# A change to a kernel

A Trainium2 kernel in raw Bass. Each change is traced through the code before it is run; then its result is given, and at the end why.

## The inputs

From the reference program:

~~~python
D_MODEL = 1024
BATCH = 1
SEQ = 256
DEPTH = 2
SC_WIDTH = D_MODEL // 2
SC_KERNEL = 3
MLA_HEADS = 8
MLA_NOPE = 64
MLA_ROPE = 32
MLA_V = 64
MLA_Q_RANK = 384
MLA_KV_RANK = 256
ROPE_BASE = 10000.0
Q_BLOCK = 128
IN_COLS = 3 * SC_WIDTH + MLA_Q_RANK + MLA_KV_RANK + MLA_ROPE
MIX_WIDTH = SC_WIDTH + MLA_HEADS * MLA_V
CONF_KERNEL = 31
CONF_WIDTH = D_MODEL
D_FF = 4 * D_MODEL
N_EVEN = (DEPTH + 1) // 2
N_ODD = DEPTH // 2
EPS = 1e-6
DEPTH_2 = 1
HEAD_DIM = 64
ROPE_THETA = 10000.0
NORM_EPS = 1e-6
NEG_INF = -1e30
DIFF_HEADS = 4
DIFF_V_DIM = 2 * HEAD_DIM
DIFF_WIDTH = DIFF_HEADS * DIFF_V_DIM
NSA_HEADS = 8
NSA_KV_GROUPS = 2
NSA_HEADS_PER_GROUP = NSA_HEADS // NSA_KV_GROUPS
NSA_WIDTH = NSA_HEADS * HEAD_DIM
KV_COLS = NSA_KV_GROUPS * HEAD_DIM
CMP_BLOCK = 32
CMP_STRIDE = 16
CMP_HIDDEN = 4 * HEAD_DIM
SLC_BLOCK = 64
SLC_TOPK = 16
WINDOW = 512
NSA_Q_BLOCK = 64
N_BRANCHES = 3
MIX_WIDTH_2 = DIFF_WIDTH + NSA_WIDTH
_drawn_inputs = setup_inputs
def setup_inputs(seed=0):
    out = dict(first_inputs(seed))
    for name, value in second_inputs(seed + 1).items():
        if name != "x":
            out[name + "_2"] = value
    return out
def setup_inputs(seed=0):
    import zlib
    import numpy as np
    out = dict(_drawn_inputs(seed))
    spreads = {}
    factors = {'even_q_norm': 8.0,
     'even_kv_norm': 7.534,
     'odd_b_pw1': 3.904,
     'odd_ln_b': 4.138,
     'lambda_q1_2': 200.0,
     'lambda_q2_2': 8.0,
     'lambda_k2_2': 8.0,
     'diff_subln_2': 3.244,
     'k_cmp_pos_2': 64.0,
     'v_cmp_pos_2': 4.585,
     'ffn_post_norm_2': 3.014,
     'lambda_k1_2': 8.0,
     'k_cmp_w1_2': 5.223,
     'k_cmp_w2_2': 5.025}
    for name, (base, spread) in spreads.items():
        noise = np.random.default_rng([zlib.crc32(name.encode()), seed]).standard_normal(out[name].shape)
        drawn = base * np.exp(spread * noise) if base else spread * noise
        out[name] = jnp.asarray(drawn.astype(out[name].dtype))
    for name, factor in factors.items():
        out[name] = (out[name] * factor).astype(out[name].dtype)
    return out
~~~

## The kernel

This version passes the check below. Parts that the changes do not touch are left out, as marked.

~~~python
from contextlib import ExitStack
import numpy as np
import concourse.bass as bass
from concourse import mybir
F32 = mybir.dt.float32
F32R = mybir.dt.float32r
BF16 = mybir.dt.bfloat16
I32 = mybir.dt.int32
ALU = mybir.AluOpType
ACT = mybir.ActivationFunctionType
AX = mybir.AxisListType.X
ds = bass.ds
P = 128
T = 256
M = T // P
D = 1024
KD = D // P
EPS = 1e-6
NEG = -1e30
SCW = 512
QR, KVR, ROPE = 384, 256, 32
NOPE, VD, NH = 64, 64, 8
QKD = NOPE + ROPE
# ... lines 24 to 27 left out
FFT = 128
# ... lines 29 to 32 left out
HD = 64
# ... lines 34 to 37 left out
PIECE = 2048
RING = 4
FF_RING = 3
C_ID, C_CAUSAL = 0, 128
# ... lines 42 to 52 left out
def shape_constants():
# ... lines 54 to 74 left out
    half = np.arange(1, FFT // 2)
# ... lines 76 to 82 left out
    row = np.arange(P)
    tokens = (row, P + row, np.where(row < 64, P + row, row))
    both = np.arange(FFT) < FFT - 2
# ... lines 86 to 110 left out
W_IN_WIDE = (FIRST["w_in_gate"], FIRST["w_in_conv"], FIRST["w_in_conv"] + 2)
# ... lines 112 to 115 left out
        self.eng, self.sem, self.count, self.turn, self.per = eng, sem, 0, None, 0
    def link(self, ins):
        self.count += 1
        ins.then_inc(self.sem, 1)
        self.eng.wait_ge(self.sem, self.count if self.turn is None else self.turn * self.per + self.count)
    def enter(self, turn, per):
        self.turn, self.per, self.at = turn, per, self.count
# ... lines 123 to 125 left out
        self.turn = None
def two_blocks(nc, a, out):
    with ExitStack() as ctx:
# ... lines 129 to 131 left out
        def S(name):
            if name not in sems:
                sems[name] = ctx.enter_context(nc.semaphore(name))
            return sems[name]
        raw = [sb(f"raw{i}", [P, PIECE]) for i in range(RING)]
        w_hi = [sb(f"w_hi{i}", [P, PIECE], F32R) for i in range(RING)]
        w_lo = [sb(f"w_lo{i}", [P, PIECE], F32R) for i in range(RING)]
        x = sb("x_res", [P, M, D])
        act_hl = sb("act_hl", [P, KD, 2 * T], F32R)
        hl2 = sb("hl2", [P, 5, 2 * T], F32R)
        nrm = sb("nrm", [P, M, D])
# ... lines 143 to 146 left out
        st = sb("st", [P, 192])
        arena = sb("arena", [P, 10752])
        ident = cst[:, C_ID:C_ID + P]
        causal = cst[:, C_CAUSAL:C_CAUSAL + P]
        def AR(at, *dims, p=P, p0=0):
            n = int(np.prod(dims))
            v = arena[p0:p0 + p, at:at + n]
            if len(dims) == 2:
                return v.rearrange("p (a b) -> p a b", a=dims[0])
            if len(dims) == 3:
                return v.rearrange("p (a b c) -> p a b c", a=dims[0], b=dims[1])
            if len(dims) == 4:
                return v.rearrange("p (a b c d) -> p a b c d", a=dims[0], b=dims[1], c=dims[2])
            return v
# ... lines 161 to 164 left out
        gate_b, gate_c = AR(0, 4, T), AR(1024, 4, T)
# ... lines 166 to 168 left out
        lat = AR(4104, M, QR + KVR)
        prob = [AR(at, M, T) for at in (4104, 4616, 1536)]
        probT = [AR(5128 + 512 * i, M, T) for i in range(4)]
        qf, kf = AR(6152, M, NH, QKD), AR(7688, M, NH, QKD)
# ... lines 173 to 175 left out
        rt2 = AR(10504, M, ROPE)
# ... lines 177 to 224 left out
        ssh = st[:, 144:148]
        ssx = st[:, 160:164]
        rs_post, rs_pre = st[:, 150:152], st[:, 152:154]
        eps_next = st[:, 168:170]
        SCALE_LATER = (1, 3)
        junk = AR(0, M, D)
# ... lines 231 to 236 stand in the diff
        ss4, rs4 = st[:, 12:16], st[:, 16:20]
        mv = st[:, 20:24].rearrange("p (m c) -> p m c", m=2)
        bns = st[:, 24:48].rearrange("p (m h c) -> p m h c", m=2, h=2)
        ss8, rs8 = st[:, 48:56], st[:, 56:64]
        nmx = [st[:, 72 + 4 * i:76 + 4 * i] for i in range(2)]
        rsum = [st[:, 80 + 4 * i:84 + 4 * i] for i in range(2)]
        rinv = [st[:, at:at + 4] for at in (88, 92, 64, 68)]
        subln = st[:, 172:173]
        ln_shift = st[:, 173:174]
        Z_GROUPS = ((0, 1), (1, 1), (2, 2), (4, 2), (6, 2))
# ... lines 247 to 258 left out
        ps = ctx.enter_context(nc.psum_tensor("ps", [P, 8, 512], F32))
        ACC, UP = 0, 4
        TURN_BANK = (ACC, ACC, ACC, ACC, UP, ACC)
# ... lines 262 to 264 left out
        def tall_out(bank, m, width=1024):
            return ps[:, bank + 2 * m:bank + 2 * m + 2, :].rearrange("p b n -> p (b n)")[:, 0:width]
        def turned(bank, k0, n):
            v = ps[:, bank:bank + 4, :].rearrange("p b (h t) -> p (b h) t", h=2)
            return v[:, k0:k0 + n, :]
        TILE_STEP = (4, 4)
# ... lines 271 to 273 left out
        def turned_tile(bank, m, j):
            return ps[:, bank + 2 * m + j, :].rearrange("p (k t) -> p k t", k=4)
# ... lines 276 to 296 left out
        piece = {}
# ... lines 298 to 315 left out
        for c, (n0, n) in enumerate(W2C):
            for j in range(4):
                k0, kn, c0, cn = (4 * (j % 2), 4, n0 + 512 * (j // 2), 512) if c == 2 else (2 * j, 2, n0, n)
# ... lines 319 to 337 left out
        def pv(tile, n):
            k, w = piece[n][0:2]
            return tile[slot_of(n)][:, 0:k * w].rearrange("p (k n) -> p k n", k=k)
        with nc.Block() as block:
            @block.sync
            def _(sp):
                def load(n):
                    k, w, srcs = piece[n]
                    if n >= back(n):
                        sp.wait_ge(S("w_split"), n - back(n) + 1)
                    dst = pv(raw, n)
                    for i, src in enumerate(srcs):
                        part = w // len(srcs)
                        sp.dma_start(dst[:, :, i * part:(i + 1) * part], src).then_inc(S(f"landed{slot_of(n)}"), 16)
                def load_gain(s, src):
                    if s >= 4:
                        sp.wait_ge(S("gain_used"), s - 3)
                    sp.dma_start(gain[s % 4][:, :], src.partition_broadcast(P)).then_inc(S(f"gain{s % 4}"), 16)
                gains = [a["sandwich_gains"][i, j, :] for i in range(2) for j in range(4)] + [
                    a["attn_pre_norm_2"][0, :], a["attn_post_norm_2"][0, :],
# ... lines 358 to 364 stand in the diff
                    sp.dma_start(dst, src).then_inc(S(sem), 16)
                small(cst[:, P:C_END], a["shape_constants"][:, P:C_END])
                for name, src in (("ln_g", a["odd_ln_g"][0]), ("ln_b", a["odd_ln_b"][0])):
                    n = src.shape[0] // P
                    small(rows[VC[name]:VC[name] + n, 0, :], src.rearrange("(k p) -> k p", p=P), "rows_in")
# ... lines 370 to 393 left out
                def load_in_loop(n, i, per, src, cols=None):
                    slot = n % RING if per == 4 else (n - FIRST["ffn"]) % FF_RING
                    sp.wait_ge(S("w_split"), i * per + (n - (RING if per == 4 else FF_RING) + 1))
                    dst = raw[slot][:, :].rearrange("p (k n) -> p k n", k=src.shape[1])
                    if cols is not None:
                        dst = dst[:, :, cols[0]:cols[1]]
                    sp.dma_start(dst, src).then_inc(S(f"landed{slot}"), 16)
                def load_conv():
# ... lines 402 to 408 left out
                    sp.wait_ge(S("bias_zero"), 1)
                    for p0 in range(0, P, 32):
                        r = p0 // 32 % 2
                        row = rawb[p0:p0 + 1, :]
# ... lines 413 to 452 left out
                sp.wait_ge(S("w_split"), n - FF_RING + 1)
                sp.dma_start(raw[slot_of(n)][:, :].rearrange("p (k n) -> p k n", k=2),
                             w_down[:, 2 * FF_BLOCKS - 2:2 * FF_BLOCKS, :]).then_inc(S(f"landed{slot_of(n)}"), 16)
                for m in range(M):
                    for h in range(2):
                        sp.wait_ge(S("x_new"), 4 * 5 + 2 * m + h + 1)
                        sp.dma_start(out[0, m * P:(m + 1) * P, 512 * h:512 * h + 512], x[:, m, 512 * h:512 * h + 512])\
                            .then_inc(S("stored"), 16)
                sp.wait_ge(S("stored"), 16 * 2 * M)
            @block.gpsimd
            def _(gp):
                me = Steps(gp, S("pool_step"))
                cursor = [0]
                def hi(n):
                    gp.wait_ge(S(f"landed{slot_of(n)}"), landed_at(n))
                    if n >= back(n):
                        gp.wait_ge(S("pe_piece"), n - back(n) + 1)
                    w = width_of(n)
                    gp.tensor_scalar(w_hi[slot_of(n)][:, 0:w], raw[slot_of(n)][:, 0:w], 1.0, 0.0,
                                     ALU.mult, ALU.add).then_inc(S("w_hi"), 1)
                def hi_until(n):
                    while cursor[0] <= min(n, N_PIECES - 1):
                        hi(cursor[0])
                        cursor[0] += 1
                def hi_in_loop(n, turn, per):
                    each = landed_at(n + per) - landed_at(n)
                    gp.wait_ge(S(f"landed{slot_of(n)}"), turn * each + landed_at(n))
                    gp.wait_ge(S("pe_piece"), turn * per + (n - back(n) + 1))
# ... lines 481 to 491 stand in the diff
                squares = [0]
                def row_rsqrt(dst, sums, m, eps=EPS):
                    squares[0] += 2
                    gp.wait_ge(S("ssq"), squares[0])
                    h = sums[:, 2 * m:2 * m + 1]
                    me.link(gp.tensor_scalar(h, h, sums[:, 2 * m + 1:2 * m + 2], eps, ALU.add, ALU.add))
                    gp.tensor_tensor(dst[:, m:m + 1], h, mhalf[:, 0:1], ALU.pow).then_inc(S("rstd"), 1)
                def next_eps(m):
                    squares[0] += 2
                    gp.wait_ge(S("ssq"), squares[0])
                    h, c = ssx[:, 2 * m:2 * m + 1], rs_pre[:, m:m + 1]
                    me.link(gp.tensor_scalar(h, h, ssx[:, 2 * m + 1:2 * m + 2], EPS, ALU.add, ALU.add))
                    me.link(gp.tensor_tensor(h, h, c, ALU.mult))
                    me.link(gp.tensor_tensor(h, h, c, ALU.mult))
                    me.link(gp.tensor_scalar(eps_next[:, m:m + 1], h, h, EPS, ALU.mult, ALU.mult))
                def boundary(s, last):
# ... lines 508 to 514 stand in the diff
                        row_rsqrt(rs_pre, ssx, 0)
                    gp.wait_ge(S("normed"), all_normed - 2)
                    if s == 4:
                        cursor[0] = last + 3
                        gp.wait_ge(S("w_hi"), cursor[0])
                        hi_until(last + 3)
                        row_rsqrt(rs_post, ssh, 1, eps[1])
                        row_rsqrt(rs_pre, ssx, 1)
                    else:
                        hi_until(last + 2)
                        row_rsqrt(rs_post, ssh, 1, eps[1])
                        if s in SCALE_LATER:
                            next_eps(1)
                        else:
                            row_rsqrt(rs_pre, ssx, 1)
# ... lines 530 to 547 stand in the diff
                        gp.memset(rawb, 0.0).then_inc(S("bias_zero"), 1)
                    with gp.Fori(0, MLP_BLOCKS - 1) as i:
                        for j in range(4):
                            hi_in_loop(n0 + 4 + j, i, 4)
                    cursor[0] = n0 + 4 * MLP_BLOCKS
                    boundary(2 * s + 2, n0 + 4 * MLP_BLOCKS - 1)
                gp.wait_ge(S("w_hi"), cursor[0])
                boundary(1, FIRST["mlp0"] - 1)
                mlp(FIRST["mlp0"], 0)
                gp.wait_ge(S("w_hi"), cursor[0])
                hi_until(FIRST["pw2"] + 3)
                for m in range(M):
                    gp.wait_ge(S("ln_stats"), m + 1)
                    me.link(gp.tensor_scalar(ss[:, m:m + 1], mv[:, m, 1:2], EPS, None, ALU.add))
                    gp.tensor_tensor(rstd[:, m:m + 1], ss[:, m:m + 1], mhalf[:, 0:1], ALU.pow)\
                        .then_inc(S("ln_rstd"), 1)
# ... lines 564 to 570 stand in the diff
                boundary(5, f0 - 1)
                with gp.Fori(0, FF_BLOCKS - 2) as i:
                    for j in range(3):
                        q = f0 + 3 + j
                        base = landed_at(q)
                        each = 32 if (q - f0 - 2) % 3 < 2 else 16
                        gp.wait_ge(S(f"landed{slot_of(q)}"), i * each + base)
                        gp.wait_ge(S("pe_piece"), i * 3 + (q - FF_RING + 1))
                        gp.sem_inc(S("pool_turn"), 1)
                        gp.tensor_scalar(w_hi[slot_of(q)][:, :], raw[slot_of(q)][:, :], 1.0, 0.0,
                                         ALU.mult, ALU.add).then_inc(S("w_hi"), 1)
# ... lines 582 to 586 left out
            def _(dve):
                me = Steps(dve, S("dve_step"))
                link = me.link
                tt, stt, tsc = dve.tensor_tensor, dve.scalar_tensor_tensor, dve.tensor_scalar
                cursor = [0]
                def lo(n, turn=0, per=0):
                    w = width_of(n)
                    dve.wait_ge(S("w_hi"), turn * per + n + 1)
                    tt(w_lo[slot_of(n)][:, 0:w], raw[slot_of(n)][:, 0:w],
                       w_hi[slot_of(n)][:, 0:w].bitcast(F32), ALU.subtract).then_inc(S("w_split"), 1)
                def lo_until(n):
                    while cursor[0] <= min(n, N_PIECES - 1):
                        lo(cursor[0])
                        cursor[0] += 1
                def lo_half(n, half):
# ... lines 602 to 604 left out
                    dve.wait_ge(S("w_hi"), n + 1)
# ... lines 606 to 609 left out
                    else:
                        ins.then_inc(S("w_split"), 1)
                        cursor[0] = n + 1
                def piece_done(n, turn=0, per=0):
                    dve.wait_ge(S("pe_piece"), turn * per + n + 1)
                def act_lo(src, k0, n, count, scale=1.0):
                    dve.wait_ge(S("act_hi"), count)
                    dst, high = act_hl[:, k0:k0 + n, T:2 * T], act_hl[:, k0:k0 + n, 0:T].bitcast(F32)
                    if scale == 1.0:
                        tt(dst, src, high, ALU.subtract).then_inc(S("act_lo"), 1)
                    else:
                        stt(dst, src, scale, high, ALU.mult, ALU.subtract).then_inc(S("act_lo"), 1)
                norms, rsts, outs, ssqs = [0], [0], [0], [0]
                his = [0]
                def next_rstd():
                    rsts[0] += 1
                    dve.wait_ge(S("rstd"), rsts[0])
                half = (slice(0, 512), slice(512, D))
# ... lines 628 to 661 left out
                def pre_tile(m, g):
# ... lines 663 to 666 left out
                    for h in half:
                        stt(nrm[:, m, h], x[:, m, h], rs_pre[:, m:m + 1], gain[g % 4][:, h], ALU.mult, ALU.mult)\
                            .then_inc(S("normed"), 1)
                def post_add_pre(s, m, g):
# ... lines 671 to 674 left out
                    for i, h in enumerate(half):
# ... lines 676 to 678 left out
                        stt(nrm[:, m, h], x[:, m, h], rs_pre[:, m:m + 1], gain[g % 4][:, h], ALU.mult, ALU.mult)\
                            .then_inc(S("normed"), 1)
                def low_tile(m, bank):
                    n = TILE_STEP[m]
                    for k0 in range(0, KD, n):
# ... lines 684 to 686 left out
                        tt(act_hl[:, k, T + m * P:T + (m + 1) * P], turned_part(bank, m, k0, n),
                           act_hl[:, k, m * P:(m + 1) * P].bitcast(F32), ALU.subtract).then_inc(S("act_lo"), 1)
# ... lines 689 to 718 left out
                    norms[0] += 2
                    dve.sem_inc(S("gain_used"), 2)
                def rope(dst, src, cos, sin, ta, tb, half):
                    idx = (slice(None),) * (len(dst.shape) - 1)
                    first, second = idx + (slice(0, half),), idx + (slice(half, 2 * half),)
                    link(tt(ta, src, cos, ALU.mult))
# ... lines 725 to 738 stand in the diff
                    for k in range(k0, k0 + TILE_STEP[m]):
                        ins = stt(act_hl[:, k, T + m * P:T + (m + 1) * P], turned_part(ACC, m, k, 1)[:, 0, :],
# ... lines 741 to 760 stand in the diff
                lo_until(3)
                def wide_sum(b, dst):
                    for j in range(2):
                        dve.wait_ge(S("half_copied"), 2 * b + j + 1)
                        c = slice(2 * j, 2 * j + 2)
                        ins = tt(dst[:, c, :], ps[:, UP + 2 * j:UP + 2 * j + 2, 0:T], ctmp[:, c, :], ALU.add)
                        ins.then_inc(S("wide_read"), 1)
                wide_sum(0, gate_b)
# ... lines 769 to 773 left out
                for i, quarter in enumerate((0.25, 0.0)):
                    turns = rt[:, 2 + i:3 + i, 0:32].rearrange("p o (m f) -> p (o m) f", m=2)
# ... lines 776 to 782 left out
                    tsc(red, red, -3.1415925, None, ALU.max).then_inc(S("angles"), 1)
# ... lines 784 to 789 left out
                stt(rt[:, 6:8, :].rearrange("p a b -> p (a b)"), bc[:, 768:832], 1.0, bc[:, 832:896],
                    ALU.mult, ALU.mult, accum_out=lam4[:, 1:2]).then_inc(S("lam_sums"), 1)
                dve.wait_ge(S("lam_exp"), 1)
                link(tt(lamn[:, :], lam4[:, 3:4], lam4[:, 2:3], ALU.subtract))
                link(tsc(lamn[:, :], lamn[:, :], -LAM_INIT, None, ALU.add))
                link(tsc(subln, subln, 1.0 - LAM_INIT, None, ALU.mult))
                link(dve.tensor_copy(mask_id[:, :], ident))
                dve.tensor_copy(mask_neg[:, :], causal).then_inc(S("mask"), 1)
# ... lines 798 to 803 stand in the diff
                    stt(lat[:, m, QR:QR + KVR], ps[:, ACC + 2 * m + 1, 0:KVR], rs4[:, 2 + m:3 + m],
                        bc[:, QR:QR + KVR], ALU.mult, ALU.mult).then_inc(S("lat_normed"), 1)
# ... lines 806 to 812 stand in the diff
                for i, (k, n) in enumerate(((0, 2), (2, 2), (4, 1))):
                    dve.wait_ge(S("lat_hi"), i + 1)
                    tt(hl2[:, k:k + n, T:2 * T], turned(ACC, k, n), hl2[:, k:k + n, 0:T].bitcast(F32),
                       ALU.subtract).then_inc(S("lat_lo"), 1)
                lo_until(FIRST["w_uq"] + 1)
# ... lines 818 to 823 stand in the diff
                    for m in range(M):
                        src = tall_out(ACC, m, NH * QKD).rearrange("p (h d) -> p h d", h=NH)[:, :, NOPE:QKD]
                        cos, sin = (cs1[:, i, m, :].unsqueeze(1).to_broadcast([P, NH, ROPE]) for i in range(2))
                        ta = AR(4104, NH, ROPE)
                        tb = AR(4360, NH, ROPE)
                        dve.wait_ge(S("q_nope"), m + 1)
                        rope(qf[:, m, :, NOPE:QKD], src, cos, sin, ta, tb, ROPE // 2).then_inc(S("q_rope"), 1)
# ... lines 831 to 857 left out
                def keys_copied(j):
                    dve.wait_ge(S("k_turned"), j + 1)
                    dve.tensor_copy(kT1[0:QKD, 2 * j:2 * j + 2, :],
                                    ps[0:QKD, UP + j, :].rearrange("p (h t) -> p h t", h=2)).then_inc(S("kT"), 1)
                kv_1 = tall_out(UP, 1).rearrange("p (h d) -> p h d", h=NH)
                piece_done(FIRST["w_ukv"])
                dve.tensor_copy(kf[:, 1, :, 0:NOPE], kv_1[:, :, 0:NOPE]).then_inc(S("kv_1"), 1)
                tt(gate_b, gate_b, gate_c, ALU.mult).then_inc(S("ya"), 1)
                keys_copied(0)
                dve.tensor_copy(v1[:, 1, :, :], kv_1[:, :, NOPE:NOPE + VD]).then_inc(S("kv_1"), 1)
# ... lines 868 to 977 left out
                def silu(g):
                    k0, kn = Z_GROUPS[g]
# ... lines 980 to 982 left out
                def z_low(g):
                    k0, kn = Z_GROUPS[g]
# ... lines 985 to 1164 left out
                def silu_gate(i):
                    for j in range(2):
                        dve.wait_ge(S("ff_half"), 2 * i + j + 1)
                        dst = (gsum, usum)[j]
# ... lines 1169 to 1200 left out
            def _(act):
                me = Steps(act, S("act_step"))
# ... lines 1203 to 1215 left out
                turns, outs = [0], [0]
                def hi(n):
                    act.wait_ge(S(f"landed{slot_of(n)}"), landed_at(n))
                    act.wait_ge(S("pe_piece"), n - back(n) + 1)
                    act.wait_ge(S("w_hi"), n)
                    w = width_of(n)
                    f(w_hi[slot_of(n)][:, 0:w], raw[slot_of(n)][:, 0:w], ACT.Copy).then_inc(S("w_hi"), 1)
# ... lines 1223 to 1238 left out
                def high_tile(m, bank):
                    n = TILE_STEP[m]
                    for k0 in range(0, KD, n):
                        turns[0] += 1
                        act.wait_ge(S("turned"), turns[0])
# ... lines 1244 to 1266 left out
                        for n in range(last + 3, min(last + 4, FIRST["ffn"] + 2) + 1):
                            hi(n)
                def high_of_turned(bank, pairs):
                    for j in range(pairs):
                        turns[0] += 1
                        act.wait_ge(S("turned"), turns[0])
# ... lines 1273 to 1294 stand in the diff
                        if b:
                            act.wait_ge(S("wide_read"), 2 * b - 1 + j)
                        f(ctmp[:, 2 * j:2 * j + 2, :], ps[:, UP + 2 * j:UP + 2 * j + 2, T:2 * T], ACT.Copy)\
                            .then_inc(S("half_copied"), 1)
                wide_half(0)
                c = FIRST["w_in_conv"]
# ... lines 1301 to 1305 left out
                    f(cs1[:, i, :, 16 * i:16 * i + 16], red, ACT.Sin).then_inc(S("sines"), 1)
                act.wait_ge(S("lam_sums"), 1)
                act.wait_ge(S("dve_step"), 1)
                f(lam4[:, 2:4], lam4[:, 0:2], ACT.Exp).then_inc(S("lam_exp"), 1)
                hi(c + 2)
# ... lines 1311 to 1318 stand in the diff
                for i, (k, n) in enumerate(((0, 2), (2, 2), (4, 1))):
                    act.wait_ge(S("lat_turned"), i + 1)
                    f(hl2[:, k:k + n, 0:T], turned(ACC, k, n), ACT.Copy).then_inc(S("lat_hi"), 1)
                hi(c + 5)
                hi(c + 6)
# ... lines 1324 to 1326 left out
                for m in range(M):
                    src = tall_out(ACC, m, NH * QKD).rearrange("p (h d) -> p h d", h=NH)[:, :, 0:NOPE]
                    f(qf[:, m, :, 0:NOPE], src, ACT.Copy).then_inc(S("q_nope"), 1)
# ... lines 1330 to 1333 left out
                f(kf[:, 0, :, 0:NOPE], kv_0[:, :, 0:NOPE], ACT.Copy).then_inc(S("kv_0"), 1)
                def queries_copied(j):
                    act.wait_ge(S("q_turned"), j + 1)
                    f(qT[0:QKD, 2 * j:2 * j + 2, :], ps[0:QKD, ACC + j, :].rearrange("p (h t) -> p h t", h=2),
                      ACT.Copy, scale=float(QKD) ** -0.5).then_inc(S("qT"), 1)
                for j in range(3):
                    queries_copied(j)
                def pair_out(h, sem, bank, k0):
                    act.wait_ge(S(sem), h + 1)
                    act_high(ps[:, bank, 0:T].unsqueeze(1), k0, 1)
                def prob_turned(h):
                    act.wait_ge(S("probs_turned"), h + 1)
                    if h >= 4:
                        act.wait_ge(S("pv"), h // 2 - 1)
                    f(probT[h % 4], ps[:, UP + 2 + h % 2, :].rearrange("p (k t) -> p k t", k=2), ACT.Copy)\
                        .then_inc(S("probT"), 1)
                def head_exp(h):
# ... lines 1351 to 1354 left out
                    for m in range(M):
                        ins = f(prob[h % 3][:, m, :], ps[:, b, m * T:(m + 1) * T], ACT.Exp, bias=nmx[b][:, m:m + 1],
                                accum_out=rsum[b][:, m:m + 1])
# ... lines 1358 to 1442 left out
                def z_tanh(g):
                    k0, kn = Z_GROUPS[g]
# ... lines 1445 to 1447 left out
                def z_high(g):
                    k0, kn = Z_GROUPS[g]
# ... lines 1450 to 1497 left out
                for j in range(4):
                    act.wait_ge(S("dqk_turned"), j + 1)
                    f(dqkT[:, 2 * j:2 * j + 2, :], ps[:, UP + j, :].rearrange("p (h t) -> p h t", h=2), ACT.Copy,
                      scale=HD ** -0.5 if j < 2 else 1.0).then_inc(S("dqkT"), 1)
# ... lines 1502 to 1505 left out
                def queries_turned(swap):
                    for j in range(2):
                        act.wait_ge(S("nq_turned"), 2 * swap + j + 1)
                        f((nqT, nqT_swap)[swap][:, 2 * j:2 * j + 2, :], ps[:, ACC + 2 + j, :].rearrange("p (h t) -> p h t", h=2), ACT.Copy,
                          scale=HD ** -0.5).then_inc(S("nqT"), 1)
                def diff_out(u):
                    act.wait_ge(S("att_out"), u + 1)
                    scale = [rinv[u % 4][:, 2 * m:2 * m + 1] for m in range(M)]
                    for m in range(M):
                        f(od[:, 2 * u + m, :], ps[:, UP + 3, m * P:(m + 1) * P], ACT.Copy, scale=scale[m])
                    for m in range(M):
                        ins = f(od_junk[:, m, :], ps[:, UP + 3, m * P:(m + 1) * P], ACT.Square, scale=scale[m],
                                accum_out=ss8[:, 2 * u + m:2 * u + m + 1])
                    ins.then_inc(S("od"), 1)
                HEADS = DH + NH
                def exponentials(u):
# ... lines 1522 to 1525 left out
                    for m, c in enumerate((slice(0, 128), slice(128, 384))):
                        for j in range(2):
                            k = 2 * m + j
                            ins = f(p2[b][:, j, c], ps[:, bank + j, c], ACT.Exp, bias=nmx[b][:, k:k + 1],
                                    accum_out=rsum[b][:, k:k + 1])
# ... lines 1531 to 1617 left out
            def _(pe):
                def mm(o, l, r, start, stop):
                    return pe.matmul(o, l, r, start=start, stop=stop, skip_group_check=True)
                def turn(o, src):
                    return pe.transpose(o, src, ident[0:src.shape[0], 0:src.shape[0]])
                def keep_warm(bank, n):
                    for _ in range(n):
                        mm(ps[:, bank, :], mask_id[:, :], mask_neg[:, :].unsqueeze(1).to_broadcast([P, 4, P]), True, True)
                def arrived(n, turn_=0, per=0):
                    pe.wait_ge(S("w_split"), turn_ * per + n + 1)
                def pv_hl(tile, n):
                    return tile[slot_of(n)][:, :].rearrange("p (k n) -> p k n", k=4)
                def piece_of(tile, n):
                    return tile[slot_of(n)][:, :].rearrange("p (k n) -> p k n", k=8)
                def wide(n, bank, lhs_k0, moving, first, last, k, cols, turn_=0, per=0, read=None, out=False):
                    wh = w_hi[slot_of(n)][:, 0:k * cols].rearrange("p (k n) -> p k n", k=k)
                    wl = w_lo[slot_of(n)][:, 0:k * cols].rearrange("p (k n) -> p k n", k=k)
# ... lines 1635 to 1652 left out
                    ins.then_inc(S("pe_piece"), 1)
                def tall(n, bank, lhs, lhs_k0, first, last, k, cols, turn_=0, per=0, tiles=range(M), free=True, half=None, apart=2, split=512, low_last=False, k_waits=None):
                    if low_last:
                        pe.wait_ge(S("w_hi"), n + 1)
                    else:
                        arrived(n, turn_, per)
                    wh = w_hi[slot_of(n)][:, 0:k * cols].rearrange("p (k n) -> p k n", k=k)
                    wl = w_lo[slot_of(n)][:, 0:k * cols].rearrange("p (k n) -> p k n", k=k)
                    for parts in ((0, 2), (1,)) if low_last else ((0, 1, 2),):
                        if parts == (1,):
                            arrived(n, turn_, per)
                        for kk in range(k):
                            if k_waits:
                                need_lows(k_waits[kk])
                            for m in tiles:
                                h = lhs[:, lhs_k0 + kk, m * P:(m + 1) * P]
                                l = lhs[:, lhs_k0 + kk, T + m * P:T + (m + 1) * P]
                                for part in parts:
                                    lt, w = ((h, wh), (h, wl), (l, wh))[part]
                                    for j, c0 in enumerate(range(0, cols, split)):
                                        if half is not None and j != half:
                                            continue
                                        c1 = min(cols, c0 + split)
                                        ins = mm(ps[:, bank + apart * m + j, 0:c1 - c0], lt, w[:, kk, c0:c1],
                                                 first and kk == 0 and part == 0, last and kk == k - 1 and part == 2)
                    if free:
                        ins.then_inc(S("pe_piece"), 1)
                    return ins
                def tall_by_tile(n, lhs, first=False, waits=None, turn_bank=None):
# ... lines 1682 to 1694 left out
                normed, lows = [0], [0]
                def turn_m(bank, m):
                    for k in range(KD):
                        if k % 4 == 0:
                            normed[0] += 1
                            pe.wait_ge(S("normed"), normed[0])
                        ins = turn(turned_tile(bank, m, k // 4)[:, k % 4, :], nrm[:, m, k * P:(k + 1) * P])
                        if (k + 1) % TILE_STEP[m] == 0:
# ... lines 1703 to 1711 stand in the diff
                            for kk in range(4):
                                ins = mm(ps[:, UP + c, toks], wl[:, kk, c * P:(c + 1) * P],
# ... lines 1714 to 1725 stand in the diff
                                tile_lows(m, 4 * h + kk)
# ... lines 1727 to 1734 stand in the diff
                        low_part(n, slice(0, T), (c,))
                        ins = low_part(n + 1, slice(0, T), (c,))
                        if c == 3:
                            ins.then_inc(S("pe_piece"), 2)
                        if out and c == 1:
                            ins.then_inc(S("front_out"), 1)
                def turn_normed():
                    for k in range(KD):
                        for m in range(M):
                            if k == 0:
                                keep_warm(SPEC + 1, 10 if m == 0 else 4)
                            if m == 0:
                                pe.wait_ge(S("normed"), normed[0] + k // 4 + 1)
# ... lines 1748 to 1754 left out
                            ins = turn(z_bank(k)[:, m * P:(m + 1) * P], nrm[:, m, k * P:(k + 1) * P])
                        ins.then_inc(S("z_turned"), 1)
                    normed[0] += 2
                def need_lows(n):
                    pe.wait_ge(S("act_lo"), n)
                pe.wait_ge(S("blank"), 1)
                keep_warm(UP + 3, 10)
# ... lines 1762 to 1778 stand in the diff
                             read=("wide_read", 2 * b - 1, 2 * b) if h == 0 else None)
                    if b == 1:
                        pe.wait_ge(S("kpe"), 1)
                        for i, (k, kn) in enumerate(((0, 2), (2, 2), (4, 1))):
                            for kk in range(k, k + kn):
                                for m in range(M):
                                    pe.wait_ge(S("lat_normed"), m + 1)
                                    ins = turn(turned(ACC, kk, 1)[:, 0, m * P:(m + 1) * P],
# ... lines 1787 to 1792 left out
                pe.wait_ge(S("wide_read"), 6)
# ... lines 1794 to 1874 left out
                def mlp(n0, s):
# ... lines 1876 to 1898 left out
                    tall_by_tile(n0 + 4 * last + 1, [(hl2, 2), (act_hl, 0), (act_hl, 2)],
                                 waits=[None, ("hid_lo", done + 1), ("hid_lo", done + 2)],
                                 turn_bank=TURN_BANK[2 * s + 2])
# ... lines 1902 to 1906 left out
                def pw_part(n, h, m, bank, parts, by_lows=False, first=False):
                    wh, wl = pv_hl(w_hi, n), pv_hl(w_lo, n)
# ... lines 1909 to 2289 left out
~~~

## The check

Each version is built for the chip and then run in the instruction-level simulator with its race detector on. The run must end, and the outputs must be finite and agree with the reference within bounds. A version can fail by a data race, a semaphore race, a deadlock, NaN or inf, wrong values, a read of memory that it has not written, or a refusal by the build. The simulator fills memory that was never written with NaN and refuses most reads of bytes that still belong to an earlier tile.

## Change 1, to the kernel above

~~~diff
--- before.py
+++ after.py
@@ -231,6 +231,9 @@
         gain_rows = AR(2048, P, p=KD)
         post_1, pre_1 = AR(4608, D), AR(5632, D)
         gain_col = st[:, 176:176 + KD]
+        eps4 = st[:, 184:188]
+        first_row = AR(5432, M, P)
+        first_row_2 = AR(5688, M, P)
         ss = st[:, 0:2]
         rstd = st[:, 2:4]
         mhalf = st[:, 4:12]
@@ -358,7 +361,10 @@
                     a["ffn_pre_norm_2"][0, :], a["ffn_post_norm_2"][0, :]]
                 for m in range(M):
                     sp.dma_start(x[:, m, :], a["x"][0, m * P:(m + 1) * P, :]).then_inc(S(f"x_in{m}"), 16)
-                    load(m)
+                for n in range(2):
+                    for j in range(2):
+                        sp.dma_start(pv(raw, n)[:, 2 * j:2 * j + 2, :], piece[n][2][0][:, 2 * j:2 * j + 2, :])\
+                            .then_inc(S(f"landed{n}" if j else f"front_landed{n}"), 16)
                 for n in range(2, 4):
                     load(n)
                 def small(dst, src, sem="small"):
@@ -481,11 +487,12 @@
                     gp.sem_inc(S("pool_turn"), 1)
                     gp.tensor_scalar(w_hi[slot_of(n)][:, :], raw[slot_of(n)][:, :], 1.0, 0.0,
                                      ALU.mult, ALU.add).then_inc(S("w_hi"), 1)
-                def rsqrt(dst, src, parts, sem):
-                    for c0, c1, scale in parts:
-                        me.link(gp.tensor_scalar(src[:, c0:c1], src[:, c0:c1], scale, EPS, ALU.mult, ALU.add))
-                    n = parts[-1][1]
-                    gp.tensor_tensor(dst[:, 0:n], src[:, 0:n], mhalf[:, 0:n], ALU.pow).then_inc(sem, 1)
+                def hi_half(n, j):
+                    gp.wait_ge(S(f"landed{n}" if j else f"front_landed{n}"), 16)
+                    c = slice(1024 * j, 1024 * j + 1024)
+                    ins = gp.tensor_scalar(w_hi[n][:, c], raw[n][:, c], 1.0, 0.0, ALU.mult, ALU.add)
+                    ins.then_inc(S("w_hi" if j else "front_hi"), 1)
+                    cursor[0] = n + 1
                 gp.memset(mask_id[:, :], 0.0)
                 gp.memset(mask_neg[:, :], 0.0).then_inc(S("blank"), 1)
                 me.link(gp.memset(mhalf, -0.5))
@@ -508,7 +515,7 @@
                     hi_until(last + 1)
                     eps = [eps_next[:, m:m + 1] if s - 1 in SCALE_LATER else EPS for m in range(M)]
                     row_rsqrt(rs_post, ssh, 0, eps[0])
-                    all_normed = 4 + 4 * s + (2 if s >= 3 else 0)
+                    all_normed = 4 * s + (2 if s >= 3 else 0)
                     if s in SCALE_LATER:
                         next_eps(0)
                     else:
@@ -530,18 +537,28 @@
                         cursor[0] = min(last + 4, FIRST["ffn"] + 2) + 1
                         gp.wait_ge(S("w_hi"), cursor[0])
                 def first_rsqrt(m):
-                    gp.wait_ge(S("first_sq"), m + 1)
-                    gp.wait_ge(S("second_sq"), m + 1)
+                    gp.wait_ge(S("first_sq"), 2 * m + 2)
                     h = ssx[:, 2 * m:2 * m + 1]
                     me.link(gp.tensor_scalar(h, h, ssx[:, 2 * m + 1:2 * m + 2], EPS, ALU.add, ALU.add))
                     gp.tensor_tensor(rs_pre[:, m:m + 1], h, mhalf[:, 0:1], ALU.pow).then_inc(S("rstd"), 1)
-                first_rsqrt(0)
-                hi_until(0)
-                first_rsqrt(1)
+                for n in range(2):
+                    for j in range(2):
+                        hi_half(n, j)
+                hi_until(3)
+                for m in range(M):
+                    first_rsqrt(m)
+                means = ssx.rearrange("p (m h) -> p m h", m=M)[:, :, 0].unsqueeze(1).to_broadcast([P, 2, M])
+                me.link(gp.tensor_scalar(eps4.rearrange("p (a m) -> p a m", a=2), means, EPS, None, ALU.mult))
                 hi_until(FIRST["w_in_tall"] + 2)
                 cursor[0] = FIRST["mlp0"]
                 gp.wait_ge(S("lat_ssq"), 4)
-                rsqrt(rs4, ss4, [(0, 2, 1.0 / QR), (2, 4, 1.0 / KVR)], S("lat_rstd"))
+                me.link(gp.tensor_tensor(ss4, ss4, eps4, ALU.add))
+                gp.tensor_tensor(rs4, ss4, mhalf[:, 0:4], ALU.pow).then_inc(S("lat_rstd"), 1)
+                gp.wait_ge(S("first_rows"), 1)
+                for i, (gate, row) in enumerate(((gate_b, first_row), (gate_c, first_row_2))):
+                    gp.wait_ge(S("wide_read"), 2 * i + 2)
+                    factor = row.rearrange("p m t -> p (m t)").unsqueeze(1).to_broadcast([P, 4, T])
+                    gp.tensor_tensor(gate, gate, factor, ALU.mult).then_inc(S("gate_scaled"), 1)
                 def mlp(n0, s):
                     hi_until(n0 + 3)
                     if s == 0:
@@ -564,7 +581,8 @@
                 boundary(3, FIRST["mlp1"] - 1)
                 mlp(FIRST["mlp1"], 1)
                 gp.wait_ge(S("od"), DH)
-                rsqrt(rs8, ss8, [(0, 8, 1.0 / P)], S("diff_rstd"))
+                me.link(gp.tensor_scalar(ss8, ss8, 1.0 / P, EPS, ALU.mult, ALU.add))
+                gp.tensor_tensor(rs8, ss8, mhalf, ALU.pow).then_inc(S("diff_rstd"), 1)
                 cursor[0] = FIRST["w_out_2"] + 4
                 gp.wait_ge(S("w_hi"), cursor[0])
                 f0 = FIRST["ffn"]
@@ -725,14 +743,13 @@
                     link(tt(tb[first], src[second], sin[first], ALU.mult))
                     link(tt(tb[second], src[first], sin[second], ALU.mult))
                     return tt(dst, ta, tb, ALU.add)
-                def first_square(m):
-                    dve.wait_ge(S(f"x_in{m}"), 16)
-                    stt(junk[:, m, 512:D], x[:, m, 512:D], 1.0 / D, x[:, m, 512:D], ALU.mult, ALU.mult,
-                        accum_out=ssx[:, 2 * m + 1:2 * m + 2]).then_inc(S("second_sq"), 1)
-                def first_norm(m):
-                    next_rstd()
-                    for h in half:
-                        tsc(nrm[:, m, h], x[:, m, h], rs_pre[:, m:m + 1], None, ALU.mult).then_inc(S("normed"), 1)
+                def first_lo_half(n, j):
+                    dve.wait_ge(S("w_hi" if j else "front_hi"), n + 1)
+                    c = slice(1024 * j, 1024 * j + 1024)
+                    ins = tt(w_lo[n][:, c], raw[n][:, c], w_hi[n][:, c].bitcast(F32), ALU.subtract)
+                    if j:
+                        ins.then_inc(S("w_split"), 1)
+                    cursor[0] = n + 1
                 def first_low(m, k0):
                     his[0] += 1
                     dve.wait_ge(S("act_hi"), his[0])
@@ -741,20 +758,20 @@
                                   gain_col[:, k:k + 1], act_hl[:, k, m * P:(m + 1) * P].bitcast(F32),
                                   ALU.mult, ALU.subtract)
                     ins.then_inc(S("act_lo"), 1)
-                first_square(0)
                 dve.wait_ge(S("gain_turned"), 1)
                 dve.tensor_copy(gain_col, ps[:, UP + 2, 0:KD]).then_inc(S("gain_col"), 1)
                 dve.wait_ge(S("gain_col"), 1)
-                first_norm(0)
-                first_square(1)
-                first_low(0, 0)
-                first_norm(1)
-                first_low(0, 4)
-                first_low(1, 0)
-                first_low(1, 4)
-                lo_until(1)
+                for m in range(M):
+                    first_low(m, 0)
+                first_lo_half(0, 0)
+                first_lo_half(0, 1)
+                for m in range(M):
+                    first_low(m, 4)
+                first_lo_half(1, 0)
+                first_lo_half(1, 1)
                 norms[0] = 1
                 dve.sem_inc(S("gain_used"), 1)
+                lo_until(2)
                 dve.wait_ge(S("cols"), 1)
                 dve.tensor_copy(col[:, 0, 0:VROWS], ps[:, ACC + 3, 0:VROWS]).then_inc(S("cols_read"), 1)
                 dve.wait_ge(S("cols_read"), 1)
@@ -798,6 +815,7 @@
                 link(dve.memset(cx[:, :, 0:1], 0.0))
                 link(dve.memset(cx[:, :, T + 1:T + 2], 0.0))
                 lo_until(FIRST["w_in_conv"] + 1)
+                dve.wait_ge(S("first_rows"), 1)
                 dve.wait_ge(S("lat_rstd"), 1)
                 for m in range(M):
                     stt(lat[:, m, 0:QR], ps[:, ACC + 2 * m, 0:QR], rs4[:, m:m + 1], bc[:, 0:QR], ALU.mult, ALU.mult)
@@ -806,7 +824,9 @@
                 kr = ps[:, ACC:ACC + 4, :].rearrange("p (m b) n -> p m b n", m=2)[:, :, 1, KVR:KVR + ROPE]
                 link(rope(rt2, kr, cs1[:, 0], cs1[:, 1], rt[:, 0:2, :], rt[:, 2:4, :], ROPE // 2))
                 for m in range(M):
-                    ins = dve.tensor_copy(kf[:, m, :, NOPE:QKD], rt2[:, m, :].unsqueeze(1).to_broadcast([P, NH, ROPE]))
+                    next_rstd()
+                    ins = tsc(kf[:, m, :, NOPE:QKD], rt2[:, m, :].unsqueeze(1).to_broadcast([P, NH, ROPE]),
+                              rs_pre[:, m:m + 1], None, ALU.mult)
                 ins.then_inc(S("kpe"), 1)
                 lo_until(FIRST["w_in_conv"] + 2)
                 wide_sum(1, gate_c)
@@ -818,6 +838,7 @@
                 lo_until(FIRST["w_ukv"])
                 wide_sum(2, cx[:, :, 1:T + 1])
                 dve.wait_ge(S("wide_read"), 6)
+                dve.wait_ge(S("gate_scaled"), 2)
                 link(tt(cx[:, :, 1:T + 1], cx[:, :, 1:T + 1], gate_c, ALU.mult))
                 def rope_queries():
                     piece_done(FIRST["w_uq"] + 1)
@@ -1273,22 +1294,23 @@
                         act_high(turned(bank, 2 * j, 2), 2 * j, 2)
                 def first_square(m):
                     act.wait_ge(S(f"x_in{m}"), 16)
-                    f(junk[:, m, 0:512], x[:, m, 0:512], ACT.Square, scale=1.0 / D ** 0.5, accum_out=ssx[:, 2 * m:2 * m + 1])\
-                        .then_inc(S("first_sq"), 1)
+                    for h in range(2):
+                        c = slice(512 * h, 512 * h + 512)
+                        f(junk[:, m, c], x[:, m, c], ACT.Square, scale=1.0 / D ** 0.5,
+                          accum_out=ssx[:, 2 * m + h:2 * m + h + 1]).then_inc(S("first_sq"), 1)
                 def first_high(m, k0):
-                    turns[0] += 1
-                    act.wait_ge(S("turned"), turns[0])
-                    for k in range(k0, k0 + TILE_STEP[m]):
+                    act.wait_ge(S("turned"), 2 * m + k0 // 4 + 1)
+                    for k in range(k0, k0 + 4):
                         ins = f(act_hl[:, k, m * P:(m + 1) * P], turned_part(ACC, m, k, 1)[:, 0, :], ACT.Copy,
                                 scale=gain_col[:, k:k + 1])
                     ins.then_inc(S("act_hi"), 1)
-                first_square(0)
                 act.wait_ge(S("gain_col"), 1)
-                first_high(0, 0)
-                first_square(1)
-                first_high(0, 4)
-                first_high(1, 0)
-                first_high(1, 4)
+                for k0 in (0, 4):
+                    for m in range(M):
+                        first_high(m, k0)
+                turns[0] = 4
+                for m in range(M):
+                    first_square(m)
                 def wide_half(b):
                     piece_done(W_IN_WIDE[b] + 1)
                     for j in range(2):
@@ -1311,8 +1333,11 @@
                 piece_done(FIRST["w_in_conv"] - 1)
                 for c0, c1, i in ((0, QR, 0), (QR, QR + KVR, 2)):
                     for m in range(M):
-                        f(lat[:, m, c0:c1], ps[:, ACC + 2 * m + i // 2, 0:c1 - c0], ACT.Square, accum_out=ss4[:, i + m:i + m + 1])\
-                            .then_inc(S("lat_ssq"), 1)
+                        f(lat[:, m, c0:c1], ps[:, ACC + 2 * m + i // 2, 0:c1 - c0], ACT.Square,
+                          scale=1.0 / (c1 - c0) ** 0.5, accum_out=ss4[:, i + m:i + m + 1]).then_inc(S("lat_ssq"), 1)
+                spread = ps[:, ACC:ACC + 4, :].rearrange("p (m b) n -> p m b n", m=2)[:, :, 1, 320:320 + P]
+                f(first_row, spread, ACT.Copy)
+                f(first_row_2, spread, ACT.Square).then_inc(S("first_rows"), 1)
                 hi(c + 3)
                 hi(c + 4)
                 wide_half(1)
@@ -1703,9 +1728,9 @@
                             ins.then_inc(S("turned"), 1)
                 def tile_lows(m, k):
                     need_lows(lows[0] + sum(KD // n for n in TILE_STEP[:m]) + k // TILE_STEP[m] + 1)
-                def wide_by_tile(n, turn_bank, between=None, out=False, turn_between=False):
-                    def by_tile(v, m):
-                        return v.rearrange("p (a t) -> p a t", a=2)[:, :, m * P:(m + 1) * P]
+                def by_tile(v, m):
+                    return v.rearrange("p (a t) -> p a t", a=2)[:, :, m * P:(m + 1) * P]
+                def wide_by_tile(n, turn_bank, out=False):
                     def low_part(piece_, toks, cs):
                         h, wl = piece_ - n, pv_hl(w_lo, piece_)
                         for c in cs:
@@ -1714,12 +1739,10 @@
                                          act_hl[:, 4 * h + kk, toks], False, h == 1 and kk == 3)
                         return ins
                     for m in range(M):
-                        if m == 1 and not turn_between:
+                        if m == 1:
                             turn_m(turn_bank, 1)
                             keep_warm(turn_bank, 4)
                         for h in range(2):
-                            if m == 0 and h == 1 and turn_between:
-                                turn_m(turn_bank, 1)
                             pe.wait_ge(S("w_hi"), n + h + 1)
                             wh = pv_hl(w_hi, n + h)
                             for kk in range(4):
@@ -1727,8 +1750,6 @@
                                 for c in range(4):
                                     ins = mm(by_tile(ps[:, UP + c, :], m), wh[:, kk, c * P:(c + 1) * P],
                                              by_tile(act_hl[:, 4 * h + kk, :], m), m == 0 and h == 0 and kk == 0, False)
-                    if between:
-                        between()
                     arrived(n)
                     arrived(n + 1)
                     for c in range(4):
@@ -1762,17 +1783,44 @@
                 pe.wait_ge(S("cst_in"), 16)
                 pe.wait_ge(S("gain0"), 16)
                 turn(ps[:, UP + 2, 0:KD], gain_rows).then_inc(S("gain_turned"), 1)
-                keep_warm(UP + 3, 10)
-                turn_m(ACC, 0)
-                keep_warm(UP + 3, 4)
+                for m in range(M):
+                    pe.wait_ge(S(f"x_in{m}"), 16)
+                    for k in range(KD):
+                        ins = turn(turned_tile(ACC, m, k // 4)[:, k % 4, :], x[:, m, k * P:(k + 1) * P])
+                        if k % 4 == 3:
+                            ins.then_inc(S("turned"), 1)
+                    keep_warm(UP + 3, 3)
                 def turn_rows():
                     pe.wait_ge(S("rows_in"), 16 * 5)
                     turn(ps[:, ACC + 3, 0:VROWS], rows[0:VROWS, 0, :]).then_inc(S("cols"), 1)
-                wide_by_tile(W_IN_WIDE[0], ACC, turn_rows, turn_between=True)
+                n = W_IN_WIDE[0]
+                for h in range(2):
+                    wh, wl = pv_hl(w_hi, n + h), pv_hl(w_lo, n + h)
+                    for kk in range(4):
+                        k = 4 * h + kk
+                        pe.wait_ge(S("front_hi" if kk < 2 else "w_hi"), h + 1)
+                        for m in range(M):
+                            need_lows(lows[0] + 2 * h + m + 1)
+                            for c in range(4):
+                                mm(by_tile(ps[:, UP + c, :], m), wh[:, kk, c * P:(c + 1) * P],
+                                   by_tile(act_hl[:, k, :], m), m == 0 and k == 0, False)
+                    if h == 1:
+                        turn_rows()
+                    arrived(n + h)
+                    for c in range(4):
+                        for kk in range(4):
+                            ins = mm(ps[:, UP + c, 0:T], wl[:, kk, c * P:(c + 1) * P], act_hl[:, 4 * h + kk, 0:T],
+                                     False, h == 1 and kk == 3)
+                    ins.then_inc(S("pe_piece"), 1)
                 lows[0] += TILE_LOWS
                 pe.wait_ge(S("cols_read"), 1)
                 for j, (k, kn) in enumerate(TALL_K):
                     tall(FIRST["w_in_tall"] + j, ACC, act_hl, k, j == 0, j == 2, kn, A_COLS, split=QR)
+                    if j == 1:
+                        pe.wait_ge(S("rstd"), 2)
+                        for m in range(M):
+                            mm(ps[:, ACC + 2 * m + 1, 320:320 + P], rs_pre[:, m:m + 1].to_broadcast([P, P]), ident,
+                               False, True)
                 for b in (1, 2):
                     for h in range(2):
                         wide(W_IN_WIDE[b] + h, UP, 4 * h, act_hl, h == 0, h == 1, 4, 512,
~~~

### Trace

1. Hunks in order.
- Views: `eps4` at st 184:188, `first_row` at arena 5432..5688, `first_row_2` at 5688..5944.
- sync: both x tiles' loads are issued first among these; pieces 0 and 1 come in two halves, on `front_landed{n}` and `landed{n}`.
- gpsimd: `rsqrt` goes, `hi_half` arrives with `front_hi`; `all_normed` falls by 4; `eps4`, and gate scaling with `first_rows` and `gate_scaled`; the diff rsqrt is inlined.
- vector: first norm and square go; `first_lo_half`; `lo_until(2)`; new waits on `first_rows` and `gate_scaled`; `kf` is scaled by `rs_pre`.
- scalar: squares come after the highs, in both halves; scaled lat squares; two row writes.
- tensor: `wide_by_tile` loses options; raw x is transposed into ACC; an open-coded first wide; a broadcast matmul into columns 320:448 of banks 1 and 3.

2. Do the split loads keep the landed counts? `load` added 16 to `landed0` for a one-source piece. Now j=1 adds that 16 and j=0 adds 16 to `front_landed0`. `hi_half` waits 16 on its own half. Piece 4 reuses slot 0 only after `w_split` 1, which `first_lo_half(0, 1)` raises. The piece table is left out; the slice `piece[n][2][0][:, 2*j:2*j+2, :]` fits a single [P,4,512] source. No shortfall appears in the counts.

3. w_hi and w_split order. gpsimd gives front_hi 1, w_hi 1, front_hi 2, w_hi 2; then `hi_until(3)` with cursor 2 gives 3 and 4. Columns 0:1024 are kk 0 and 1. PE waits `front_hi` h+1 for kk<2 and `w_hi` h+1 for kk 2,3, so each read follows its writer. DVE writes w_lo halves under the same waits, and j=1 raises `w_split`; the first half is an earlier instruction on a strict FIFO engine, so `arrived(n + h)` covers both halves.

4. Are transposes, highs and lows counted alike? PE raises `turned` 1,2 for m=0 (banks 0,1) and 3,4 for m=1 (banks 2,3). `first_high` runs (0,0),(1,0),(0,4),(1,4), waiting 1,3,2,4. DVE runs `first_low` in the same order with `act_hi` 1..4. PE needs lows 2h+m+1: h=0 takes 1,2 and h=1 takes 3,4. The sequences agree. DVE reads bank 0 while ACT is on bank 2, then bank 2 against bank 1, bank 1 against bank 3. A DVE read of a bank starts only after ACT's read of it has completed, so the collision the Trainium skill describes on its PSUM page does not arise. `turns[0] = 4` leaves ACT's counter where four turns put it.

5. Accumulation bits in banks 4..7. `start` is true only at m=0, k=0 per c. It clears the whole bank, including what `keep_warm` left in bank 7 and the gain turn in bank 6. m=1's first write finds clear bits and overwrites. Low products then add into columns 0:256, already written for both tiles. Bank 6 was read by DVE's `gain_col` before any `act_lo`, so PE's overwrite is ordered.

6. Does anything stall? PE at h=1 issues `turn_rows` into bank 3 after lows 4, so bank 3 has been read. DVE then does `lo_until(2)`, needing w_hi 3, which gpsimd reaches without PE. `cols` and `cols_read` follow. `pe_piece` becomes 1 after h=0 and 2 after h=1, each after the last read of that piece. gpsimd's `first_rsqrt` needs `first_sq` 2 and 4; ACT supplies them right after its highs, before `wide_half(0)`. PE waits `rstd` 2 after tall j=1; no producer of it needs tall j=1. gpsimd's hi(4) then needs only `pe_piece` 1 and the load. No cycle.

7. The broadcast matmul: stationary `rs_pre[:, m:m+1].to_broadcast([P, P])`, moving `ident`, both fp32. Out[i, n] is the sum over k of rs[k]·I[k, n] = rs[n], the token's factor on every partition. It passes start False; are bits at 320:448 clear? A_COLS splits at 384, so bank 2m+1 takes 672−384 = 288 columns. Tall j=0's first matmul there has start and clears the 2 KiB bank. Later talls set only columns below 288. The spread overwrites, and tall j=2 does not touch it. A zero step in the stationary operand is a free-dim step, with partitions in dim 0; the range the Trainium skill's TensorE page gives for column steps under fast weight load includes 0, though that mode excludes fp32.

8. Reading it back: ACT has waited `piece_done(FIRST["w_in_conv"] - 1)`, which is the last tall, after the spread in PE order. `spread` is [P,2,128], matching `first_row`. ACT reads banks 1 and 3 while DVE could read them for lat; `dve.wait_ge(S("first_rows"), 1)` stands before those reads. PE's later turns into ACC wait `lat_normed`, hence after ACT too.

9. The algebra. Raw u stands for u·r with r² = 1/h, h = mean square + EPS. The lat norm needs u·(mean u² + EPS·h)^−½. `eps4` is EPS·h laid as (a m), matching `ss4` index i+m with i in 0,2. The squares carry 1/sqrt(width), so `ss4` holds means. `means` reads the linked, final h of both tiles. `gate_b` takes r; `gate_c` takes r², which covers itself and the raw `cx`. The rotary key takes `rs_pre`. All five column groups get their factor.

10. Gate ordering: `wide_read` 2 follows `wide_sum(0, gate_b)`, and 4 follows `wide_sum(1, gate_c)`. DVE waits `gate_scaled` 2 before the first use of `gate_c` as a factor, and `gate_b` is used later still. gpsimd waiting for `wide_read` 4 blocks nobody: pieces from conv to mlp0 are split by ACT. `wide_sum(1)` needs only PE and ACT. Both operands are SBUF.

11. Space: lat ends at 4104+1280 = 5384, `qf` starts at 6152, so 5432..5944 lies between. probT[0] overlaps `first_row`, but ACT writes it after `probs_turned`, a chain behind DVE's `gate_scaled` wait. Some view definitions are left out, so a hidden neighbour there, or one at st 184:188, cannot be excluded. `junk` spans 0..2048 and is now wholly ACT's; `gate_b` is written after `half_copied`, a later completion of the same FIFO.

12. Removed waits. `normed` loses four increments in `first_norm`, PE's opening `turn_m` calls are gone and `all_normed` drops 4, so the three agree. `next_rstd` is still called twice early, for 1 and 2. pool_step links total four before and after this section (2+2 against 2+1+1). `second_sq` has no visible waiter. `mhalf` is 8 wide, enough for the diff pow.

13. Weighing: no fault follows from the printed lines. The riskiest new access is the spread in columns 320:448 with start False beside open groups; tall j=0's start clears the bank, and DVE's wait on `first_rows` closes the shared-bank read. Left-out callers of `wide_by_tile` and left-out views are the remaining doubt. The forecast is a pass.

Verdict before the run: it passes the check (chance of passing: 82 in 100).

### Result

The version passed the check. It also gave the right result on a Trainium2 chip.

## Why change 1 passed

A near version failed with a data race:

~~~text
PsumBankConflict: PSUM bank conflict (core 0): Activation READ(ps) and the earlier PE WRITE(ps) both use PSUM bank 1, partitions 0-31, and nothing orders them: the earlier instruction is PE instruction #227 and engine Activation is only synchronized with PE instructions through #226.
Prior Instruction I-3028 :  PE Matmult wait:S[rstd]>=2 out=[dt.float32@ps_set+832:[[4096, 128], [1, 128]]] in=[dt.float32@cst_set:[[632, 128], [1, 128]], dt.float32@st_set+152:[[192, 128], [0, 128]]] start_tensor_calc=True stop_tensor_calc=True tile_size=(128, 128) tile_position=(0, 0) 
[cut]
~~~

From that version to this one:

~~~diff
--- before.py
+++ after.py
@@ -1336,5 +1336,4 @@
                         f(lat[:, m, c0:c1], ps[:, ACC + 2 * m + i // 2, 0:c1 - c0], ACT.Square,
                           scale=1.0 / (c1 - c0) ** 0.5, accum_out=ss4[:, i + m:i + m + 1]).then_inc(S("lat_ssq"), 1)
-                act.wait_ge(S("rows_spread"), 1)
                 spread = ps[:, ACC:ACC + 4, :].rearrange("p (m b) n -> p m b n", m=2)[:, :, 1, 320:320 + P]
                 f(first_row, spread, ACT.Copy)
@@ -1818,8 +1817,9 @@
                 for j, (k, kn) in enumerate(TALL_K):
                     tall(FIRST["w_in_tall"] + j, ACC, act_hl, k, j == 0, j == 2, kn, A_COLS, split=QR)
-                pe.wait_ge(S("rstd"), 2)
-                for m in range(M):
-                    ins = mm(ps[:, ACC + 2 * m + 1, 320:320 + P], rs_pre[:, m:m + 1].to_broadcast([P, P]), ident, True, True)
-                ins.then_inc(S("rows_spread"), 1)
+                    if j == 1:
+                        pe.wait_ge(S("rstd"), 2)
+                        for m in range(M):
+                            mm(ps[:, ACC + 2 * m + 1, 320:320 + P], rs_pre[:, m:m + 1].to_broadcast([P, P]), ident,
+                               False, True)
                 for b in (1, 2):
                     for h in range(2):
~~~

The place most easily broken is the broadcast matmul into columns `320:320 + P` of banks 1 and 3. ScalarE squares columns of those banks after one wait, `piece_done(FIRST["w_in_conv"] - 1)`, which the last tall's `pe_piece` meets.

Here the matmul is issued at `if j == 1:`, before the j == 2 tall. That tall's increment sits on a later matmul, and matmuls complete in program order (skill page), so the wait covers the spread.

In the near version it came after the loop. The message says Activation was synchronized only through PE #226, with #227 the spread: `ps_set+832` is 512 + 320, bank 1. The Activation instruction is not printed; likely it is the Square over the KVR columns, which stood before `act.wait_ge(S("rows_spread"), 1)`. That wait came too late, and disjoint columns do not help: the PSUM page's rule is bank × quadrant.

The move also forces `False` as the start flag. By the PSUM page a start clears the bank's bits, so `True` between j == 1 and j == 2 would make the j == 2 tall overwrite partial sums (not run). Tall j == 0 has already cleared the bits at 320:448, so the spread overwrites.

The trace in hindsight. Step 8 decided it: "which is the last tall, after the spread in PE order"; step 7 closed the start flag.

One loose count, step 9: "All five column groups" holds only if the two latent ranks count as one. `IN_COLS` has six: three of `SC_WIDTH`, then `MLA_Q_RANK`, `MLA_KV_RANK` and `MLA_ROPE`; the step treats all six, so its conclusion stands.

Step 7's 672 rests on `A_COLS`, which is left out, though reads up to `KVR + ROPE`, 288, support it. Step 2 guessed the piece table, and step 11 left hidden views open. The pass settles those three for the simulator, and the correct chip result agrees. The message's operand step `[0, 128]` shows the broadcast stationary operand reached the simulator in the near version. Step 11 also named too few printed neighbours: besides `probT[0]`, `probT[1]` (from 5640), `post_1` (4608 to 5632) and `pre_1` (from 5632) overlap the new rows, and the step does not order them.

To carry over. When a PE write is added to a PSUM bank × quadrant that another engine reads, check that the reader's first access to that bank × quadrant after it waits for something that implies the write complete (such as an increment on that write, on a later matmul or on a later PE drain, or one from an engine that has itself waited for such an increment, as `first_rows` is for VectorE here), whatever the columns; if the write moves inside an open accumulation group in that bank × quadrant, check that its start flag does not clear the group's bits.
